# A change to a kernel

A Trainium2 kernel in raw Bass. Each change is traced through the code before it is run; then its result is given, and at the end why.

## The inputs

From the reference program:

~~~python
D_MODEL = 1024
BATCH = 1
SEQ = 512
DEPTH = 1
D_MIX = D_MODEL
DA_HEADS = 4
DA_HEAD_DIM = 64
DA_VAL_DIM = 2 * DA_HEAD_DIM
DA_QK = DA_HEADS * 2 * DA_HEAD_DIM
DA_WIDTH = DA_HEADS * DA_VAL_DIM
ML_HEADS = 4
ML_HEAD_DIM = (D_MIX - DA_WIDTH) // ML_HEADS
ML_WIDTH = ML_HEADS * ML_HEAD_DIM
ML_CONV = 4
ML_CHUNK = 64
IN_SPLITS = (DA_QK, DA_QK, DA_WIDTH, ML_WIDTH, ML_WIDTH, ML_WIDTH, ML_WIDTH, ML_HEADS, ML_HEADS)
N_IN = sum(IN_SPLITS)
MEM_LEN = 256
X_HEADS = 4
X_HEAD_DIM = D_MODEL // X_HEADS
N_GROUPS = 4
EXPERTS_PER_GROUP = 8
N_EXPERTS = N_GROUPS * EXPERTS_PER_GROUP
TOP_K = 2
D_EXPERT = 512
MOE_BLOCK = 128
Q_BLOCK = 128
ROPE_THETA = 10000.0
EPS = 1e-6
DEPTH_2 = 2
D_CONV = 512
CONV_WIDTH = 31
N_HEADS = 8
D_HEAD_OUT = 64
D_ATTN = N_HEADS * D_HEAD_OUT
D_MIX_2 = D_CONV + D_ATTN
Q_LORA = 256
KV_LORA = 128
N_IDX_HEADS = 8
D_IDX = 64
TOPK_MAX = 256
N_BUCKETS = 32
MAX_DISTANCE = 128
D_IN_PROJ = sum(SPLIT_SIZES)
_drawn_inputs = setup_inputs
def setup_inputs(seed=0):
    out = dict(first_inputs(seed))
    for name, value in second_inputs(seed + 1).items():
        if name != "x":
            out[name + "_2"] = value
    return out
def setup_inputs(seed=0):
    import zlib
    import numpy as np
    out = dict(_drawn_inputs(seed))
    spreads = {}
    factors = {'ml_conv_b': 3.072,
     'ml_norm_g': 3.132,
     'norm_x_g': 4.985,
     'norm_mem_g': 5.74,
     'b_router_group': 11.576,
     'b_router_expert': 5.286,
     'conv_b_2': 3.305,
     'conv_ln_b_2': 4.816,
     'q_norm_g_2': 3.356}
    for name, (base, spread) in spreads.items():
        noise = np.random.default_rng([zlib.crc32(name.encode()), seed]).standard_normal(out[name].shape)
        drawn = base * np.exp(spread * noise) if base else spread * noise
        out[name] = jnp.asarray(drawn.astype(out[name].dtype))
    for name, factor in factors.items():
        out[name] = (out[name] * factor).astype(out[name].dtype)
    return out
~~~

## The kernel

This version passes the check below. Parts that the changes do not touch are left out, as marked.

~~~python
import math
from contextlib import ExitStack
import numpy as np
import concourse.bass as bass
from concourse import mybir
F32 = mybir.dt.float32
U32 = mybir.dt.uint32
ALU = mybir.AluOpType
ACT = mybir.ActivationFunctionType
AX = mybir.AxisListType
T = 512
D = 1024
EPS = 1e-6
BIG = -1.0e30
TAKEN = -3.0e38
SLOTS = 5
NE = 32
CAP = 512
BLK = 64
NX = 15
def layout(fields):
    at, n = {}, 0
    for name, w in fields:
        at[name] = (n, w)
        n += w
    return at, n
CONSTS = [
    ("ident", 128), ("flip", 128), ("causal", 128), ("causalT", 128), ("ones", 128), ("swap", 128),
    ("before", 128), ("cos", 512), ("sin", 512), ("sel4", 512), ("bucket", 384), ("pad", 128),
    ("iota8", 8), ("iota32", 32), ("slotid", 8), ("high", 1), ("half", 1),
]
PARAMS = [
    ("gmix", 8), ("gx", 8), ("gmem", 8), ("subln", 1), ("lam", 256), ("mconvw", 32), ("mconvb", 8),
    ("mgate", 8), ("mnorm", 4), ("brout", 36), ("relb", 8), ("c", 8), ("rel31", 8),
] + [(n + str(l), w) for l in range(2) for n, w in (
    ("gpre", 8), ("bshift", 8), ("bscale", 8), ("convw", 124), ("convb", 4), ("lng", 4), ("lnb", 4),
    ("qg", 2), ("kvg", 1))]
C_AT, C_N = layout(CONSTS)
P_AT, P_N = layout(PARAMS)
class Queue:
    def __init__(self, eng, sem, serial):
        self.eng = eng
        self.sem = sem
        self.serial = serial
        self.n = 0
        self.seen = {}
    def wait(self, toks):
        for t in toks:
            if t is None:
                continue
            if isinstance(t, list):
                self.wait(t)
                continue
            sem, v = t
            if self.seen.get(sem.name, 0) < v:
                self.seen[sem.name] = v
                self.eng.wait_ge(sem, v)
    def __call__(self, fn, *toks, own=None):
        self.wait(toks)
        if (self.serial if own is None else own) and self.n:
            self.wait([(self.sem, self.n)])
        self.n += 1
        fn(self.eng).then_inc(self.sem, 1)
        return (self.sem, self.n)
    def plain(self, fn, *toks):
        self.wait(toks)
        fn(self.eng)
    def dma(self, fn, sem, count, *toks):
        self.wait(toks)
        if self.n:
            self.wait([(self.sem, self.n)]) if self.serial else None
        count[0] += 16
        fn(self.eng).then_inc(sem, 16)
        return (sem, count[0])
    def now(self):
        return (self.sem, self.n) if self.n else None
class Banks:
    def __init__(self, tiles):
        self.tiles = tiles
        self.free = [None] * len(tiles)
        self.held = [False] * len(tiles)
        self.at = 0
    def get(self):
        assert not all(self.held)
        i = self.at % len(self.tiles)
        while self.held[i]:
            self.at += 1
            i = self.at % len(self.tiles)
        self.at += 1
        self.held[i] = True
        return i, self.tiles[i], self.free[i]
    def release(self, i, tok):
        self.free[i] = tok
        self.held[i] = False
def build(nc, a, out, stop=None, dbg=None):
    ctx = ExitStack()
    with ctx:
        def sem(name):
            return ctx.enter_context(nc.semaphore(name))
        nfree = 53000
        arena = ctx.enter_context(nc.sbuf_tensor("arena", [128, nfree], F32))
        banks = Banks([ctx.enter_context(nc.psum_tensor(f"bank{i}", [128, 512], F32)) for i in range(8)])
        top = [0]
        def region(n):
            at = top[0]
            top[0] += n
            assert top[0] <= nfree, top[0]
            return at
        def view(at, *shape):
            n = 1
            for s in shape:
                n *= s
            v = arena[:, at:at + n]
            if len(shape) == 2:
                v = v.rearrange("p (a b) -> p a b", a=shape[0])
            elif len(shape) == 3:
                v = v.rearrange("p (a b c) -> p a b c", a=shape[0], b=shape[1])
            return v
        h3_d = nc.dram_tensor("h3_rows", [2 * T, D], F32).ap()
        y_d = nc.dram_tensor("y_rows", [2 * T, D], F32).ap()
        tab_d = nc.dram_tensor("slot_rows", [(NE + 1) * CAP, 1], U32).ap()
        u_d = nc.dram_tensor("bias_rows", [8, 384], F32).ap()
        PE = Queue(nc.tensor, sem("pe"), False)
        V = Queue(nc.vector, sem("dve"), True)
        A = Queue(nc.scalar, sem("act"), True)
        G = Queue(nc.gpsimd, sem("pool"), True)
        SP = Queue(nc.sync, sem("sp"), False)
# ... lines 128 to 132 left out
        def fetch(src, *shape):
            s = ring_next[0] % SLOTS
            ring_next[0] += 1
            dst = view(ring_at + s * 4096, *shape)
            tok = SP.dma(lambda e: e.dma_start(dst, src), ring_sem[s], ring_n[s], ring_free[s])
            return dst, tok, s
        def borrow():
            s = ring_next[0] % SLOTS
            ring_next[0] += 1
            return ring_at + s * 4096, ring_free[s], s
        def done_with(slot, tok):
            ring_free[slot] = tok
        def rows(w, k, n):
            return w.rearrange("(p k) n -> p k n", k=k)
        c_at = region(C_N)
        p_at = region(P_N)
        s_c = sem("s_c")
        n_c = [0]
        cst = view(c_at, C_N)
        prm = view(p_at, P_N)
        t_c = A.dma(lambda e: e.dma_start(cst, a["consts"]), s_c, n_c)
        t_c = A.dma(lambda e: e.dma_start(prm, a["params"]), s_c, n_c)
        def C(name, lo=0, hi=None):
            at, w = C_AT[name]
            return cst[:, at + lo:at + (w if hi is None else hi)]
        def P(name, lo=0, hi=None):
            at, w = P_AT[name]
            return prm[:, at + lo:at + (w if hi is None else hi)]
        ident = C("ident")
        X = view(region(4096), 4, 1024)
        s_x = sem("s_x")
        n_x = [0]
        t_X = SP.dma(lambda e: e.dma_start(X, a["x"].rearrange("(t p) d -> p t d", p=128)), s_x, n_x)
        HT_at = region(4096)
        HT = view(HT_at, 8, 512)
        MOD = view(region(32), 4, 8)
        CACT = view(region(8), 8)
        base = top[0]
        small_at = nfree - 600
        sm = view(small_at, 600)
        small_next = [0]
        def small(n):
            if small_next[0] + n > 600:
                small_next[0] = 0
            at = small_next[0]
            small_next[0] += n
            return sm[:, at:at + n]
        s_misc = sem("s_misc")
        n_misc = [0]
        s_out = sem("s_out")
        n_out = [0]
        def fence():
            return [PE.now(), V.now(), A.now(), G.now()]
        turn = [0]
        def evac(dst, src, *toks, eng=None):
            turn[0] += 1
            if eng is None:
                eng = "av"[turn[0] % 2]
            if eng == "v":
                return V(lambda e: e.tensor_copy(dst, src), *toks, own=False)
            return A(lambda e: e.copy(dst, src), *toks, own=False)
        def rsqrt(dst, src, scale, tok):
            n = dst.shape[1]
            t = V(lambda e: e.tensor_scalar(dst, src, scale, EPS, ALU.mult, ALU.add), tok)
            return G(lambda e: e.tensor_tensor(dst, dst, C("half").broadcast_to([128, n]), ALU.pow), t)
        def dump(name, ap, *toks):
            if dbg is not None and name in dbg:
                t = SP.dma(lambda e: e.dma_start(dbg[name], ap), s_out, n_out, *fence())
                for q in (PE, V, A, G):
                    q.wait([t])
        def norm_rows(src, nt, junk, xn, tok, free):
            ss = small(nt)
            for t in range(nt):
                tt = A(lambda e, t=t: e.activation(junk, src[:, t, :], ACT.Square, accum_out=ss[:, t:t + 1]),
                       tok, free)
            r = small(nt)
            tt = rsqrt(r, ss, 1.0 / D, tt)
            for t in range(nt):
                tt = V(lambda e, t=t: e.tensor_scalar(xn[:, t, :], src[:, t, :], r[:, t:t + 1], None, ALU.mult),
                       tt, free, own=False)
            return tt
        def to_features(xn, nt, dst, scale, bias, tok, free):
            toks = []
            for k in range(8):
                i, b, bt = banks.get()
                for t in range(nt):
                    src = xn[:, t, :].rearrange("p (q k) -> p k q", k=8)[:, k, :]
                    tp = PE_t(b[:, t * 128:(t + 1) * 128], src, ident, tok, bt, last=(t == nt - 1))
                d, s = dst[:, k, 0:nt * 128], b[:, 0:nt * 128]
                if k % 2:
                    if bias is None:
                        te = V(lambda e, k=k, d=d, s=s: e.tensor_scalar(d, s, scale[:, k:k + 1], None, ALU.mult),
                               tp, free, own=False)
                    else:
                        te = V(lambda e, k=k, d=d, s=s: e.tensor_scalar(d, s, scale[:, k:k + 1], bias[:, k:k + 1],
                                                                        ALU.mult, ALU.add), tp, free, own=False)
                else:
                    te = A(lambda e, k=k, d=d, s=s: e.activation(d, s, ACT.Identity, scale=scale[:, k:k + 1],
                                                                 bias=0.0 if bias is None else bias[:, k:k + 1]),
                           tp, free, own=False)
                banks.release(i, te)
                toks.append(te)
            return toks
        def PE_t(o, i, idn, *toks, last=True):
            if last:
                return PE(lambda e: e.transpose(o, i, idn), *toks)
            PE.plain(lambda e: e.transpose(o, i, idn), *toks)
        def mm(o, pairs, *toks, first=True, end=True, signal=True):
            PE.wait(toks)
            n = len(pairs)
            for j, (l, r) in enumerate(pairs):
                f = lambda e, j=j, l=l, r=r: e.matmul(o, l, r, start=(first and j == 0), stop=(end and j == n - 1))
                if j == n - 1 and signal:
                    return PE(f)
                PE.plain(f)
        def pipelined(steps, pace=1):
            live = []
            for s in [x for st in steps for x in [st] + [None] * (pace - 1)] + [None] * 16:
                if s is not None:
                    live.insert(0, s)
                for g in list(live):
                    if next(g, g) is g:
                        live.remove(g)
            assert not live
        def chains(*lists):
            n = max(len(c) for c in lists)
            last = [None] * len(lists)
            for i in range(n):
                for j, c in enumerate(lists):
                    for fn in c[i * len(c) // n:(i + 1) * len(c) // n]:
                        last[j] = V(fn, last[j], own=last[j] is None)
            return V.now()
        GG = [view(c_at + C_AT["cos"][0] + l * 1024, 1024) for l in range(2)]
        s_bg = sem("s_bg")
        n_bg = [0]
        t_cact = A(lambda e: e.activation(CACT, P("c"), ACT.Silu), t_c)
        mod_free = [None]
        def modulate(l, part, n, acc, *toks):
            w, tw, sl = fetch(rows(a[f"w_ada{l}"], 8, 3072)[:, :, part * 1024 + n * 512:part * 1024 + n * 512 + 512], 8, 512)
            V(lambda e: e.tensor_scalar(acc, w[:, 0, :], CACT[:, 0:1], None, ALU.mult), tw, t_cact, mod_free[0], list(toks))
            for k in range(1, 8):
                tv = V(lambda e: e.scalar_tensor_tensor(out=acc, in0=w[:, k, :], scalar=CACT[:, k:k + 1], in1=acc,
                                                        op0=ALU.mult, op1=ALU.add))
            done_with(sl, tv)
            return tv
# ... lines 278 to 285 left out
            if part == 0:
                tv = V(lambda e: e.tensor_tensor(dst, b[:, 0:8], P(f"bshift{l}"), ALU.add), tp)
            else:
                V(lambda e: e.tensor_tensor(dst, b[:, 0:8], P(f"bscale{l}"), ALU.add), tp)
                V(lambda e: e.tensor_scalar(dst, dst, 1.0, None, ALU.add))
                tv = V(lambda e: e.tensor_tensor(dst, dst, P(f"gpre{l}"), ALU.mult))
            banks.release(i, tv)
        def gate_columns(l, n, acc, bg, bp, tv, tb, t_free):
            i, b, bt = banks.get()
            tp = mm(b[:, :], [(C("ones"), acc)], tv, bt)
            mod_free[0] = tp
            V(lambda e: e.tensor_tensor(bg, bg, b[:, :], ALU.add), tp, tb)
            tv = V(lambda e: e.tensor_tensor(GG[l][:, n * 512:(n + 1) * 512], bg, bp, ALU.mult), t_free)
            banks.release(i, tv)
            return tv
        xn_at = base
        XN = view(xn_at, 4, 1024)
        junk = view(nfree - 600 - 1024, 1024)
        t = norm_rows(X, 4, junk, XN, [t_X, t_c], None)
        th = to_features(XN, 4, HT, P("gmix"), None, [t, t_c], None)
        dump("hT", HT, th)
        bar = fence()
        top[0] = base
        QT = view(region(2048), 4, 512)
        KT = view(region(2048), 4, 512)
        VV = view(region(2048), 4, 512)
        MQ = view(region(2048), 4, 512)
        MK = view(region(2048), 4, 512)
        MV = view(region(4 * 4 * 129), 4, 4, 129)
        MO = view(region(2048), 4, 512)
        GT = view(region(32), 4, 8)
        scr = top[0]
        w_in = rows(a["w_in"], 8, 3592)
        macc = view(nfree - 600 - 1024, 1024)
        mods = [(l, part, n) for l in range(2) for part in range(2) for n in range(2)]
        mod_last = []
        def next_mod():
            if mod_last:
                modulated(*mod_last.pop())
            if mods:
                l, part, n = mods.pop(0)
                tv = modulate(l, part, n, macc[:, n * 512:(n + 1) * 512], bar)
                if n == 1:
                    mod_last.append((l, part, macc, tv))
        raw_at = region(2 * 512)
        rt_at = region(2 * 512)
        for qi, dst in ((0, QT), (1, KT)):
            w, tw, sl = fetch(w_in[:, :, qi * 512:(qi + 1) * 512], 8, 512)
            for f in range(4):
                i, b, bt = banks.get()
                tp = mm(b[:, :], [(w[:, k, f * 128:(f + 1) * 128], HT[:, k, :]) for k in range(8)], tw, th, bt)
                j = (qi * 4 + f) % 2
                raw = view(raw_at + j * 512, 512)
                tmp = view(rt_at + j * 512, 512)
                te = A(lambda e, raw=raw, b=b, qi=qi: e.activation(raw, b[:, :], ACT.Copy, scale=0.125 if qi == 0 else 1.0),
                       tp, bar, V.now())
                banks.release(i, te)
                i2, b2, bt2 = banks.get()
                tp2 = mm(b2[:, :], [(C("swap"), raw)], te, bt2, bar)
                V(lambda e, tmp=tmp, b2=b2: e.tensor_tensor(tmp, b2[:, :], C("sin"), ALU.mult), tp2, own=False)
                V(lambda e, raw=raw: e.tensor_tensor(raw, raw, C("cos"), ALU.mult), te)
                tv = V(lambda e, raw=raw, tmp=tmp, f=f, dst=dst: e.tensor_tensor(dst[:, f, :], raw, tmp, ALU.add))
                banks.release(i2, tv)
            done_with(sl, tp)
            next_mod()
        t_qk = tv
        dump("QT", QT)
        dump("KT", KT)
        def token_major(w, tw, act, put, *toks):
            for t in range(4):
                i, b, bt = banks.get()
                tp = mm(b[:, :], [(act[:, k, t * 128:(t + 1) * 128], w[:, k, :]) for k in range(8)], tw, bt, *toks)
                banks.release(i, put(t, b, tp))
            return tp
        w, tw, sl = fetch(w_in[:, :, 1024:1536], 8, 512)
        tp = token_major(w, tw, HT, lambda t, b, tp: evac(VV[:, t, :], b[:, :], tp, bar))
        done_with(sl, tp)
        next_mod()
# ... lines 364 to 410 left out
        t_g = V(lambda e: e.tensor_tensor(GT, b[:, 0:32].rearrange("p (t g) -> p t g", t=4),
                                          P("mgate").unsqueeze(1).broadcast_to([128, 4, 8]), ALU.add), tp, bar)
        banks.release(i, t_g)
        next_mod()
        next_mod()
        assert not mods and not mod_last
        bar = fence()
        lam = P("lam")
        lt = small(128)
        ls = small(2)
        nlam = small(1)
        V(lambda e: e.tensor_tensor(lt.rearrange("p (a b) -> p a b", a=2),
                                    lam.rearrange("p (a c b) -> p a c b", a=2, c=2)[:, :, 0, :],
                                    lam.rearrange("p (a c b) -> p a c b", a=2, c=2)[:, :, 1, :], ALU.mult), t_c)
        t = V(lambda e: e.tensor_reduce(ls, lt.rearrange("p (a b) -> p a b", a=2), AX.X, ALU.add))
        le = small(2)
        t = A(lambda e: e.activation(le, ls, ACT.Exp), t)
        V(lambda e: e.tensor_tensor(nlam, le[:, 1:2], le[:, 0:1], ALU.subtract), t)
# ... lines 429 to 451 left out
        Y = view(HT_at, 4, 1024)
# ... lines 453 to 457 left out
        ST = view(region(128), 8, 16)
# ... lines 459 to 507 left out
        bar = fence()
        KX = view(base + 8192, 8, 256)
        VX = view(base + 10240, 2, 1024)
        M = view(base + 2048, 2, 1024)
# ... lines 512 to 520 left out
        GS = small(32)
# ... lines 522 to 524 left out
        YM = Y[:, :, 512:1024]
# ... lines 526 to 531 left out
        DN = view(region(64), 8, 8)
        em = GS[:, 16:32].rearrange("p (t h) -> p t h", t=4)
        def ml_head(h):
# ... lines 535 to 537 left out
            NB, NBM = nb[:, 0:512], nb[:, 512:1024]
# ... lines 539 to 587 left out
        bar = fence()
# ... lines 589 to 611 left out
        SQ = view(base, 4, 512)
        s4 = small(16)
        r4 = small(16)
        def per_head(yv, s):
            return V(lambda e: e.tensor_reduce(s, yv.rearrange("p t (h e) -> p t h e", h=4), AX.X, ALU.add))
        def wide(s):
            return s.rearrange("p (t h) -> p t h", t=4).unsqueeze(3).broadcast_to([128, 4, 4, 128])
        def heads(v):
            return v.rearrange("p t (h e) -> p t h e", h=4)
        YD = Y[:, :, 0:512]
# ... lines 622 to 635 left out
        YT = view(base + 4096, 8, 512)
# ... lines 637 to 665 left out
        t_X = project("w_out", YT, tys)
        dump("x1", X)
        def finish(tok):
            SP.dma(lambda e: e.dma_start(out.rearrange("(t p) d -> p t d", p=128), X), s_out, n_out, tok)
            SP.wait([(s_out, n_out[0])])
        if stop == "mixer":
            return finish(t_X)
        bar = fence()
        XN = view(base, 4, 1024)
        OT = view(base, 8, 512)
        QX = view(base + 4096, 8, 512)
        top[0] = base + 10240 + 2048
        pxs = Banks([view(region(256), 256) for _ in range(8)])
        PXT_at = region(2 * 1024)
        junk = view(region(1024), 1024)
        t = norm_rows(X, 4, junk, XN, [t_X], bar)
        th = to_features(XN, 4, HT, P("gx"), None, t, bar)
        for n in range(2):
            w, tw, sl = fetch(rows(a["w_xq"], 8, 1024)[:, :, n * 512:(n + 1) * 512], 8, 512)
# ... lines 685 to 694 left out
        XS = view(region(128), 8, 16)
        pt_toks = {}
        def x_step(h, t):
            PT = view(PXT_at + (h % 2) * 1024, 2, 512)
# ... lines 699 to 706 left out
            for u in range(2):
                te = A(lambda e: e.activation(ps[u][1], b[:, 256 * u:256 * u + 256], ACT.Exp, bias=xs[:, u:u + 1],
                                              accum_out=xs[:, 2 + u:3 + u]), tv, ps[u][2], own=False)
            banks.release(i, te)
            yield
            tr = V(lambda e: e.reciprocal(xs[:, 4:6], xs[:, 2:4]), te, own=False)
            yield
            tv = [V(lambda e: e.tensor_scalar(ps[u][1], ps[u][1], xs[:, 4 + u:5 + u], None, ALU.mult), tr, own=False)
                  for u in range(2)]
            yield
# ... lines 717 to 729 left out
            if t == 2:
                for c in range(2):
# ... lines 732 to 735 left out
                    banks.release(i, te)
                    toks_o.append(te)
                free_pt[h % 2] = tp
        pipelined([x_step(h, t) for h in range(4) for t in (0, 2)], pace=1)
        t_X = project("w_xo", OT, toks_o)
        if stop == "cross":
            return finish(t_X)
        bar = fence()
        top[0] = base
        REP = view(region(1024), 1024)
        TAB = view(region(132), 132).bitcast(U32)
        W12 = view(region(8), 2, 4)
        IDX = view(region(32), 32).bitcast(U32)
        IDY = view(region(32), 32).bitcast(U32)
        XE = view(region(16), 16).bitcast(U32)
        XR = view(region(16), 16).bitcast(U32)
        XT_ = view(region(1), 1).bitcast(U32)
        IXR = view(region(2), 2).bitcast(U32)
        IXF = view(region(2), 2)
        IXY = view(region(2), 2).bitcast(U32)
        moe_at = top[0]
        XN = view(region(4096), 4, 1024)
        junk = view(region(1024), 1024)
        s_g = sem("s_g")
        n_g = [0]
        s_h3 = sem("s_h3")
        n_h3 = [0]
        s_tab = sem("s_tab")
        n_tab = [0]
        t_rep = SP.dma(lambda e: e.dma_start(REP, a["gffn"].broadcast_to([128, 1024])), s_g, n_g, bar)
        t = V(lambda e: e.memset(TAB, 2 * T), bar)
        SP.dma(lambda e: e.dma_start(tab_d.rearrange("(p c) o -> p (c o)", p=128), TAB), s_tab, n_tab, t)
        t_tab = (s_tab, n_tab[0])
        t = norm_rows(X, 4, junk, XN, [t_X], bar)
        for tt in range(4):
            t = V(lambda e: e.tensor_tensor(XN[:, tt, :], XN[:, tt, :], REP, ALU.mult), t_rep)
        for j in range(2):
            t_h3 = SP.dma(lambda e: e.dma_start(h3_d[j * T:(j + 1) * T, :].rearrange("(t p) d -> p t d", p=128), XN),
                          s_h3, n_h3, t)
        toks = []
        for k in range(8):
            i, b, bt = banks.get()
            for tt in range(4):
                tp = PE_t(b[:, tt * 128:(tt + 1) * 128], XN[:, tt, :].rearrange("p (q k) -> p k q", k=8)[:, k, :], ident,
                          t, bt, last=(tt == 3))
            te = evac(HT[:, k, :], b[:, :], tp)
            banks.release(i, te)
            toks.append(te)
        w, tw, sl = fetch(rows(a["w_router"], 8, 36), 8, 36)
        i, b, bt = banks.get()
        for tt in range(4):
            tp = mm(b[:, tt * 36:(tt + 1) * 36], [(HT[:, k, tt * 128:(tt + 1) * 128], w[:, k, :]) for k in range(8)],
                    tw, toks, bt)
        done_with(sl, tp)
        LG = view(region(144), 4, 36)
        t = V(lambda e: e.tensor_tensor(LG, b[:, 0:144].rearrange("p (t g) -> p t g", t=4),
                                        P("brout").unsqueeze(1).broadcast_to([128, 4, 36]), ALU.add), tp)
        banks.release(i, t)
        GP = view(region(32), 4, 8)
        GM = view(region(32), 4, 8)
        GI = view(region(32), 4, 8).bitcast(U32)
        gif = view(region(4), 4)
        gw = view(region(4), 4)
        GE = view(region(16), 4, 4)
        OHG = view(region(16), 4, 4)
        EL = view(region(32), 4, 8)
        ELT = view(region(32), 4, 8)
        EM = view(region(32), 4, 8)
        EI = view(region(32), 4, 8).bitcast(U32)
        EID = view(region(8), 2, 4)
        ex = view(region(4), 4)
        dn4 = view(region(4), 4)
        AH = view(region(256), 8, 32)
        AS = view(region(128), 4, 32)
        PP = view(region(256), 8, 32)
        DST = view(region(8), 8)
        DSTU = view(region(8), 8).bitcast(U32)
        SIDU = view(region(8), 8).bitcast(U32)
        CN = view(region(32), 32)
        NB = view(region(32), 32)
        NT = view(region(32), 32)
        CU = view(region(32), 32)
        XC = view(region(NX * 32), NX, 32)
        xe = view(region(16), 16)
        xb = view(region(16), 16)
        TR = view(region(128), 128)
        TF = view(region(128), 128)
# ... lines 823 to 827 left out
        V(lambda e: e.tensor_copy(gif, GI[:, :, 0]))
        t = V(lambda e: e.tensor_tensor(GE, LG[:, :, 0:4], GM[:, :, 0:1].broadcast_to([128, 4, 4]), ALU.subtract))
        t = A(lambda e: e.activation(GE, GE, ACT.Exp), t)
        V(lambda e: e.tensor_reduce(gw, GE, AX.X, ALU.add), t)
        V(lambda e: e.reciprocal(gw, gw))
        V(lambda e: e.tensor_tensor(OHG, C("iota8", 0, 4).unsqueeze(1).broadcast_to([128, 4, 4]),
                                    gif.unsqueeze(2).broadcast_to([128, 4, 4]), ALU.is_equal))
        for g in range(4):
            o = EL if g == 0 else ELT
            V(lambda e: e.tensor_tensor(o, LG[:, :, 4 + 8 * g:12 + 8 * g], OHG[:, :, g:g + 1].broadcast_to([128, 4, 8]),
                                        ALU.mult))
            if g:
# ... lines 840 to 853 left out
        eid8 = EID.rearrange("p j t -> p (j t)")
        V(lambda e: e.tensor_tensor(AH, C("iota32").unsqueeze(1).broadcast_to([128, 8, 32]),
                                    eid8.unsqueeze(2).broadcast_to([128, 8, 32]), ALU.is_equal))
        t = V(lambda e: e.tensor_tensor(AS, AH[:, 0:4, :], AH[:, 4:8, :], ALU.add))
        i, b, bt = banks.get()
        for tt in range(4):
            mm(b[:, tt * 32:(tt + 1) * 32], [(C("ones") if q < tt else C("before"), AS[:, q, :]) for q in range(tt + 1)],
               t, bt)
        tp = mm(b[:, 128:160], [(C("ones"), AS[:, q, :]) for q in range(4)])
        V(lambda e: e.tensor_tensor(PP.rearrange("p (j t) e -> p j (t e)", j=2),
                                    b[:, 0:128].unsqueeze(1).broadcast_to([128, 2, 128]),
                                    AH.rearrange("p (j t) e -> p j (t e)", j=2), ALU.mult), tp)
        V(lambda e: e.tensor_reduce(DST, PP, AX.X, ALU.add))
        V(lambda e: e.scalar_tensor_tensor(out=DST, in0=eid8, scalar=float(CAP), in1=DST, op0=ALU.mult, op1=ALU.add))
        V(lambda e: e.tensor_copy(DSTU, DST))
        t_dst = V(lambda e: e.tensor_copy(SIDU, C("slotid")))
        t = V(lambda e: e.tensor_copy(CN, b[:, 128:160]))
        banks.release(i, t)
        V(lambda e: e.tensor_scalar(NB, CN, float(BLK), None, ALU.is_gt))
        for lim in range(2 * BLK, CAP, BLK):
            V(lambda e: e.scalar_tensor_tensor(out=NB, in0=CN, scalar=float(lim), in1=NB, op0=ALU.is_gt, op1=ALU.add))
        V(lambda e: e.memset(NT, 0.0))
        V(lambda e: e.tensor_tensor_scan(CU, NB, NT, 0.0, ALU.add, ALU.add))
        V(lambda e: e.tensor_copy(XT_, CU[:, 31:32]))
        turns = C("iota32", 0, NX)
        V(lambda e: e.tensor_tensor(XC, CU.unsqueeze(1).broadcast_to([128, NX, 32]),
                                    turns.unsqueeze(2).broadcast_to([128, NX, 32]), ALU.is_le))
        xe = xe[:, 0:NX]
        xb = xb[:, 0:NX]
        V(lambda e: e.tensor_reduce(xe, XC, AX.X, ALU.add))
        V(lambda e: e.tensor_tensor(XC, XC, NB.unsqueeze(1).broadcast_to([128, NX, 32]), ALU.mult))
        V(lambda e: e.tensor_reduce(xb, XC, AX.X, ALU.add))
        V(lambda e: e.tensor_tensor(xb, turns, xb, ALU.subtract))
        V(lambda e: e.tensor_scalar(xb, xb, 1.0, None, ALU.add))
        V(lambda e: e.scalar_tensor_tensor(out=xb, in0=xe, scalar=float(CAP // BLK), in1=xb, op0=ALU.mult, op1=ALU.add))
        V(lambda e: e.tensor_scalar(xb, xb, float(NE * CAP // BLK), None, ALU.min))
        V(lambda e: e.tensor_copy(XR[:, 0:NX], xb))
        V(lambda e: e.tensor_scalar(xe, xe, NE - 1.0, None, ALU.min))
        t_xe = V(lambda e: e.tensor_copy(XE[:, 0:NX], xe))
        s_sc = sem("s_sc")
        n_sc = [0]
        for q in range(8):
            G.dma(lambda e: e.indirect_dma_start(
                out=tab_d, out_offset=bass.IndirectOffsetOnAxis(ap=DSTU[:, q:q + 1], axis=0),
                in_=SIDU[:, q:q + 1], in_offset=None), s_sc, n_sc, t_tab, t_dst)
        t_sc = (s_sc, n_sc[0])
        t = SP.dma(lambda e: e.dma_start(TR[0:32, :].bitcast(U32), tab_d[0:NE * CAP, :].rearrange(
            "(e s) o -> e (s o)", e=NE)[:, 0:128]), s_tab, n_tab, t_sc)
        V(lambda e: e.tensor_copy(TF[0:32, :], TR[0:32, :].bitcast(U32)), t)
        V(lambda e: e.tensor_scalar(TR[0:32, 0:64], TF[0:32, 0:64], 2.0, None, ALU.mult))
        t = V(lambda e: e.tensor_scalar(TR[0:32, 64:128], TF[0:32, 0:64], 2.0, 1.0, ALU.mult, ALU.add))
        i, b, bt = banks.get()
        PE_t(b[0:64, 0:32], TF[0:32, 0:64], ident[0:32, 0:32], t, bt, last=False)
        tp = PE_t(b[:, 32:64], TR[0:32, :], ident[0:32, 0:32])
        V(lambda e: e.tensor_copy(IDX[0:64, :], b[0:64, 0:32]), tp)
        t_idx = V(lambda e: e.tensor_copy(IDY, b[:, 32:64]))
        banks.release(i, t_idx)
        bar = fence()
        top[0] = moe_at
        xg_at = region(2 * 1024)
        xt_at = region(2 * 512)
        hs_at = region(2 * 512)
        ht_at = region(2 * 256)
        yb_at = region(2 * 512)
        s_xg = [sem("s_xg0"), sem("s_xg1")]
# ... lines 919 to 932 left out
        def w_block(name, e, k):
            return a[name][e].rearrange("(p k) n -> p k n", k=k)
        def gather(q, idx, *toks):
            j = q % 2
            return G.dma(lambda e: e.indirect_dma_start(
                out=view(xg_at + j * 1024, 1024)[0:BLK, :], out_offset=None, in_=h3_d,
                in_offset=bass.IndirectOffsetOnAxis(ap=idx, axis=0), bounds_check=2 * T - 1, oob_is_err=False),
                s_xg[j], n_xg[j], free_x[j], list(toks))
        def block_up(q, w1s, w3s, tg_):
# ... lines 942 to 965 left out
        def block_down(q, w2s, th_, idy):
# ... lines 967 to 982 left out
                            first=(k == 0), end=(k == 3), signal=(k == 3 and n == 1))
            te = evac(yb, b[:, :], tp, sc_done[j], eng="a")
            banks.release(i, te)
            done_with(sl2, tp)
            ht_free[j] = tp
            sc_done[j] = G.dma(lambda e: e.indirect_dma_start(
                out=y_h, out_offset=bass.IndirectOffsetOnAxis(ap=idy, axis=0), in_=yb, in_offset=None,
                bounds_check=4 * T - 1, oob_is_err=False), s_ys[j], n_ys[j], te)
        macc = view(region(512), 512)
        BG = view(region(512), 512)
        BP = view(region(512), 512)
        i, b, bt = banks.get()
        tp = mm(b[0:8, 0:384], [(P("relb")[0:32, :], C("bucket")[0:32, :])], bt)
        UR = BG[:, 0:384]
        t_u = V(lambda e: e.tensor_copy(UR[0:8, :], b[0:8, 0:384]), tp, bar)
        banks.release(i, t_u)
        s_u = sem("s_u")
        n_u = [0]
        t_ud = SP.dma(lambda e: e.dma_start(u_d, UR[0:8, :]), s_u, n_u, t_u)
        gates = [(l, n) for l in range(2) for n in range(2)]
        gate_last = []
        gate_free = [[t_ud, bar]]
        def next_gate():
            if gate_last:
                l, n, tv = gate_last.pop()
                gate_free[0] = gate_columns(l, n, macc, BG, BP, tv, (s_bg, n_bg[0]), t_u)
            elif gates:
                l, n = gates.pop(0)
                for dst, name in ((BG, "b_gate"), (BP, "g_post")):
                    SP.dma(lambda e: e.dma_start(dst, a[name + str(l)][:, n * 512:(n + 1) * 512].broadcast_to([128, 512])),
                           s_bg, n_bg, gate_free[0])
                gate_last.append((l, n, modulate(l, 2, n, macc, bar)))
        g_tok = [gather(0, IDX[0:BLK, 0:1], t_idx, t_h3), gather(1, IDX[0:BLK, 1:2])]
        th_prev = None
        for e_ in range(NE):
            tu = block_up(e_, w_block("w1", e_, 8), w_block("w3", e_, 8), g_tok[e_ % 2])
            if e_ + 2 < NE:
                g_tok[e_ % 2] = gather(e_ + 2, IDX[0:BLK, e_ + 2:e_ + 3])
            if e_:
                block_down(e_ - 1, w_block("w2", e_ - 1, 4), th_prev, IDY[:, e_ - 1:e_])
            th_prev = tu
            if e_ % 3 == 1:
                next_gate()
        block_down(NE - 1, w_block("w2", NE - 1, 4), th_prev, IDY[:, NE - 1:NE])
        w1r = a["w1"].rearrange("e (p k) n -> e p k n", k=8)
        w3r = a["w3"].rearrange("e (p k) n -> e p k n", k=8)
        w2r = a["w2"].rearrange("e (p k) n -> e p k n", k=4)
        tabr = tab_d.rearrange("(u s) o -> u s o", s=BLK)
        queues = [PE, V, A, G, SP]
        counted = list(zip(ring_sem, ring_n))
        t_ys = list(sc_done)
# ... lines 1034 to 1036 left out
        for x_ in range(NX):
            before = [q.n for q in queues]
            dmas_before = [n[0] for _, n in counted]
            seen = [dict(q.seen) for q in queues]
            with nc.If(total > x_):
                ev = nc.sync.value_load(XE[0:1, x_:x_ + 1], min_val=0, max_val=NE - 1)
                rv = nc.sync.value_load(XR[0:1, x_:x_ + 1], min_val=0, max_val=NE * CAP // BLK)
                for h in range(2):
                    t = SP.dma(lambda e: e.dma_start(IXR[64 * h:64 * h + 64, 0:1],
                                                     tabr[bass.ds(rv, 1), :, :].rearrange("u s o -> (u s) o")),
                               s_xi, n_xi, t_sc, G.now(), sc_done)
                V(lambda e: e.tensor_copy(IXF[:, 0:1], IXR[:, 0:1]), t)
                V(lambda e: e.tensor_scalar(IXF[:, 0:1], IXF[:, 0:1], 2.0, C("high"), ALU.mult, ALU.add))
                t = V(lambda e: e.tensor_copy(IXY[:, 0:1], IXF[:, 0:1]), sc_done)
                tgx = gather(x_, IXR[0:BLK, 0:1], t)
                wv = [w[bass.ds(ev, 1)].rearrange("e p k n -> (e p) k n") for w in (w1r, w3r, w2r)]
                tu = block_up(x_, wv[0], wv[1], tgx)
                block_down(x_, wv[2], tu, IXY[:, 0:1])
                SP.wait([PE.now(), V.now(), sc_done])
            with nc.Else():
                for q, n0 in zip(queues, before):
                    if q.n > n0:
                        q.eng.wait_ge(q.sem, n0)
                        q.eng.sem_inc(q.sem, q.n - n0)
                for (sem_, n), n0 in zip(counted, dmas_before):
                    if n[0] > n0:
                        SP.eng.wait_ge(sem_, n0)
                        SP.eng.sem_inc(sem_, n[0] - n0)
            for q, was in zip(queues, seen):
                q.seen = was
        bar = fence()
        top[0] = moe_at
        Y01 = [view(region(4096), 4, 1024) for _ in range(2)]
        junk = view(region(1024), 1024)
        s_yl = [sem(f"s_yl{t}") for t in range(4)]
        n_yl = [[0] for _ in range(4)]
        t_rep = SP.dma(lambda e: e.dma_start(REP, a["gfinal"].broadcast_to([128, 1024])), s_g, n_g, bar)
        t_y = []
        for t in range(4):
            for j in range(2):
                lo = j * T + t * 128
                ty = SP.dma(lambda e: e.dma_start(Y01[j][:, t, :], y_d[lo:lo + 128, :]), s_yl[t], n_yl[t], bar, t_ys)
            t_y.append(ty)
        XN2 = view(base + 2048 + 4096, 4, 1024)
        xs1 = view(region(8), 8)
        t_xn = []
        t_X = []
        rs1 = []
        def final_norm(t, n):
            ta = A(lambda e: e.activation(junk, X[:, t, :], ACT.Square, accum_out=xs1[:, n * 4 + t:n * 4 + t + 1]),
                   V.now(), own=False)
            return rsqrt(xs1[:, n * 4 + t:n * 4 + t + 1], xs1[:, n * 4 + t:n * 4 + t + 1], 1.0 / D, ta)
        def first_part(t):
            for j in range(2):
                V(lambda e: e.scalar_tensor_tensor(out=X[:, t, :], in0=Y01[j][:, t, :], scalar=W12[:, j, t:t + 1],
                                                   in1=X[:, t, :], op0=ALU.mult, op1=ALU.add), t_y[t])
            if stop != "moe":
                rs1.append(final_norm(t, 0))
        def second_part(t):
            V(lambda e: e.scalar_tensor_tensor(out=X[:, t, :], in0=X[:, t, :], scalar=xs1[:, t:t + 1], in1=REP,
                                               op0=ALU.mult, op1=ALU.mult), rs1[t], t_rep)
            rs1.append(final_norm(t, 1))
        def third_part(t):
            t_xn.append(V(lambda e: e.tensor_scalar(XN2[:, t, :], X[:, t, :], xs1[:, 4 + t:5 + t], None, ALU.mult),
                          rs1[4 + t]))
        for t in range(6):
# ... lines 1103 to 1106 left out
            if stop != "moe" and t >= 2:
                third_part(t - 2)
        t_X = V.now()
        if stop in ("moe", "first"):
            return finish(t_X)
        bar = fence()
        top[0] = base
        TB = view(region(2048), 8, 256)
        GA_GC = region(4096)
        YT2 = view(GA_GC, 8, 512)
        GC = view(GA_GC, 4, 512)
        GA = view(GA_GC + 2048, 4, 512)
        YC = view(region(2048), 4, 512)
        PADC = view(region(4 * 542), 4, 542)
        CQ = view(region(1024), 2, 512)
        KV = view(region(512), 512)
        KVT = view(region(512), 4, 128)
        KI = view(region(512), 512)
        WI = view(region(32), 4, 8)
        MADD = view(region(2048), 4, 512)
        QI_at = region(2048)
        QI = view(QI_at, 4, 512)
        QQ = view(HT_at, 8, 512)
        t1_at = region(2 * 512)
        t2_at = region(2 * 512)
        M8 = view(region(24), 3, 8)
        region_ds = region(128)
        jk_at = base + 2048 + 4096 + 2048 + 4 * 542
        xn2_at = base + 2048 + 4096
        XN = view(xn2_at, 4, 1024)
        junk = view(t1_at, 1024)
        FH = view(QI_at, 8, 256)
        s_fh = sem("s_fh")
        n_fh = [0]
        t = SP.dma(lambda e: e.dma_start(FH, bass.AP(u_d.tensor, 0, [[1, 128], [384, 8], [1, 256]])), s_fh, n_fh, bar,
                   t_ud)
        for g in range(4):
            i, b, bt = banks.get()
            for q in range(2):
                tp = mm(b[:, q * 256:(q + 1) * 256], [(C("flip"), FH[:, 2 * g + q, :])], t, bt)
            for q in range(2):
                t_tb = V(lambda e: e.tensor_scalar(TB[:, 2 * g + q, :], b[:, q * 256:(q + 1) * 256],
                                                   P("rel31", 2 * g + q, 2 * g + q + 1), None, ALU.subtract), tp, bar)
            banks.release(i, t_tb)
        s_ki = sem("s_ki")
        n_ki = [0]
        def inverse_root(dst, src, scale, *toks):
            V(lambda e: e.tensor_scalar(dst, src, scale, EPS, ALU.mult, ALU.add), *toks)
            t = A(lambda e: e.activation(dst, dst, ACT.Sqrt), V.now())
            return V(lambda e: e.reciprocal(dst, dst), t)
        def norm_tile(t, tok, *free):
            ss = small(1)
            r = small(1)
            ta = A(lambda e: e.activation(junk, X[:, t, :], ACT.Square, accum_out=ss), tok, list(free))
            tr = rsqrt(r, ss, 1.0 / D, ta)
            return V(lambda e: e.tensor_scalar(XN[:, t, :], X[:, t, :], r, None, ALU.mult), tr, list(free), own=False)
        def layer(l, t_xn):
            th = to_features(XN, 4, HT, MOD[:, 2 * l + 1, :], MOD[:, 2 * l, :], t_xn, fence())
            bar = fence()
            w_in2 = rows(a[f"w2_in{l}"], 8, 2504)
            V(lambda e: e.memset(PADC[:, :, 0:30], 0.0), bar)
            tmp = Banks([view(t1_at, 512), view(t1_at + 512, 512), view(t2_at, 512), view(t2_at + 512, 512)])
            tmp.free = [bar] * 4
            def feat(w, lo, m=128):
                return [(w[:, k, lo:lo + m], HT[:, k, :]) for k in range(8)]
            wu, twu, slu = fetch(w_in2[:, :, 0:512], 8, 512)
            wg, twg, slg = fetch(w_in2[:, :, 512:1024], 8, 512)
            def glu_products(f):
                iu, bu, btu = banks.get()
                mm(bu[:, :], feat(wu, f * 128), twu, btu, th)
                ig, bg, btg = banks.get()
                return iu, bu, ig, bg, mm(bg[:, :], feat(wg, f * 128), twg, btg)
            def glu_gate(f, iu, bu, ig, bg, tp):
                it, sg, tt = tmp.get()
                ta = A(lambda e: e.activation(sg, bg[:, :], ACT.Sigmoid), tp, tt)
                banks.release(ig, ta)
                tv = V(lambda e: e.tensor_tensor(PADC[:, f, 30:542], sg, bu[:, :], ALU.mult), ta)
                tmp.release(it, tv)
                banks.release(iu, tv)
            cw = P(f"convw{l}")
            def conv_taps(f):
                yc, x = YC[:, f, :], PADC[:, f, :]
                ops = [lambda e: e.tensor_scalar(yc, x[:, 0:512], cw[:, f * 31:f * 31 + 1], P(f"convb{l}", f, f + 1),
                                                 ALU.mult, ALU.add)]
                for j in range(1, 31):
                    ops.append(lambda e, j=j: e.scalar_tensor_tensor(
                        out=yc, in0=x[:, j:j + 512], scalar=cw[:, f * 31 + j:f * 31 + j + 1], in1=yc,
                        op0=ALU.mult, op1=ALU.add))
                return ops
# ... lines 1196 to 1203 left out
            for f in range(3):
# ... lines 1205 to 1208 left out
                banks.release(i, te)
                t_raw.append(te)
            i, b, bt = banks.get()
            tp = mm(b[0:72, :], feat(w, 384, 72), bt)
# ... lines 1213 to 1216 left out
            for t in range(4):
                tp = PE_t(b[:, t * 8:(t + 1) * 8], KI[64:72, t * 128:(t + 1) * 128], ident[64:72, 64:72], te, bt,
                          last=(t == 3))
            t_ki = [te, SP.dma(lambda e: e.dma_start(KI[64:128, :], KI[0:64, :]), s_ki, n_ki, te, tp)]
            t_wi = A(lambda e: e.activation(WI, b[:, 0:32].rearrange("p (t h) -> p t h", t=4), ACT.Copy,
                                            scale=512 ** -0.5), tp, bar)
# ... lines 1223 to 1225 left out
            for srcs, g, n in groups:
                for src in srcs:
                    it, sq, tt = tmp.get()
                    sqs.append((it, sq, A(lambda e: e.activation(sq, src, ACT.Square), tt)))
            sums = []
# ... lines 1231 to 1265 left out
            def index_scores(t):
                nk = (t + 1) * 128
                S = MADD[:, t, 0:nk]
# ... lines 1269 to 1287 left out
            def best_keys(t):
                nk = (t + 1) * 128
                S = MADD[:, t, 0:nk]
                m8 = M8[:, t - 1, :]
                ops = [lambda e: e.tensor_tensor(S[:, nk - 128:nk], S[:, nk - 128:nk], C("causal"), ALU.add)]
                for r_ in range(16):
                    ops.append(lambda e: e.max(m8, S))
                    ops.append(lambda e: e.match_replace(S, m8, S, TAKEN))
                ops.append(lambda e: e.tensor_scalar(S, S, -2.0e38, BIG, ALU.is_gt, ALU.mult))
                return ops
# ... lines 1298 to 1318 left out
            def conv_out(t_yc):
                w, tw, sl = fetch(a[f"w_pw2{l}"].rearrange("(k p) n -> p k n", p=128), 4, 512)
                for f in range(4):
                    i, b, bt = banks.get()
                    tp = mm(b[:, :], [(w[:, k, f * 128:(f + 1) * 128], YC[:, k, :]) for k in range(4)], tw, t_yc, bt)
                    t_y1 = V(lambda e: e.tensor_tensor(GC[:, f, :], GC[:, f, :], b[:, :], ALU.mult), tp, t_gate)
                    banks.release(i, t_y1)
                done_with(sl, tp)
                return t_y1, tp
            wq, twq, slq = fetch(a[f"w_uq{l}"].rearrange("(k p) n -> p k n", p=128), 2, 1024)
            def queries(h0, h1):
                for h in range(h0, h1):
                    i, b, bt = banks.get()
                    tp = mm(b[:, :], [(wq[:, k, h * 128:(h + 1) * 128], CQ[:, k, :]) for k in range(2)], twq, bt)
                    t = A(lambda e: e.activation(QQ[:, h, :], b[:, :], ACT.Copy, scale=128 ** -0.5), tp, t_proj)
                    banks.release(i, t)
                return t, tp
# ... lines 1336 to 1367 left out
            DS = view(region_ds, 8, 16)
# ... lines 1369 to 1476 left out
        t_X, t_xn = layer(0, t_xn)
        if stop == "layer0":
            return finish(t_X)
        t_X, _ = layer(1, t_xn)
        finish(t_X)
def bucket_of(n):
    n = np.maximum(n, 0)
    nf = np.maximum(n, 1).astype(np.float32)
    ratio = np.log(nf / np.float32(16)) / np.float32(math.log(8.0))
    large = 16 + (ratio * np.float32(16)).astype(np.int32)
    return np.where(n < 16, n, np.minimum(large, 31))
def constants():
    c = np.zeros((128, C_N), np.float32)
    def put(name, v):
        at, w = C_AT[name]
        v = np.asarray(v, np.float32)
        c[:v.shape[0], at:at + v.shape[1]] = v
# ... lines 1494 to 1509 left out
    put("iota8", np.tile(np.arange(8), (128, 1)))
    put("iota32", np.tile(np.arange(32), (128, 1)))
# ... lines 1512 to 1515 left out
def kernel(**inputs):
    import concourse.bacc as _bacc
    from concourse.bass_utils import run_bass_kernel_spmd as _run
    arrays = arrange(inputs)
    nc = _bacc.Bacc("TRN2", target_bir_lowering=False, num_devices=1)
    aps = {n: nc.dram_tensor("in_" + n, v.shape, mybir.dt.from_np(v.dtype), kind="ExternalInput").ap()
           for n, v in arrays.items()}
    out = nc.dram_tensor("out_0", (T, D), F32, kind="ExternalOutput").ap()
    build(nc, aps, out)
    r = _run(nc, [{"in_" + n: v for n, v in arrays.items()}], core_ids=[0])
    return r.results[0]["out_0"].reshape(1, T, D)
# ... lines 1527 to 1529 left out
    def put(name, v):
        at, w = P_AT[name]
        prm[:v.shape[0], at:at + w] = v
    def cols(v, k=8):
        return v.reshape(128, k)
    def chunks(v, k):
        return v.reshape(k, 128).transpose(1, 0)
    def every(v):
        return np.broadcast_to(v.reshape(1, -1), (128, v.size))
# ... lines 1539 to 1583 left out
~~~

## The check

Each version is built for the chip and then run in the instruction-level simulator with its race detector on. The run must end, and the outputs must be finite and agree with the reference within bounds. A version can fail by a data race, a semaphore race, a deadlock, NaN or inf, wrong values, a read of memory that it has not written, or a refusal by the build. The simulator fills memory that was never written with NaN and refuses most reads of bytes that still belong to an earlier tile.

## Change 1, to the kernel above

~~~diff
--- before.py
+++ after.py
@@ -26,8 +26,8 @@
     return at, n
 CONSTS = [
     ("ident", 128), ("flip", 128), ("causal", 128), ("causalT", 128), ("ones", 128), ("swap", 128),
-    ("before", 128), ("cos", 512), ("sin", 512), ("sel4", 512), ("bucket", 384), ("pad", 128),
-    ("iota8", 8), ("iota32", 32), ("slotid", 8), ("high", 1), ("half", 1),
+    ("before", 128), ("iota8", 8), ("iota32", 32), ("slotid", 8), ("high", 1), ("half", 1),
+    ("cos", 512), ("sin", 512), ("sel4", 512), ("bucket", 384), ("pad", 128),
 ]
 PARAMS = [
     ("gmix", 8), ("gx", 8), ("gmem", 8), ("subln", 1), ("lam", 256), ("mconvw", 32), ("mconvb", 8),
@@ -150,7 +150,8 @@
         n_c = [0]
         cst = view(c_at, C_N)
         prm = view(p_at, P_N)
-        t_c = A.dma(lambda e: e.dma_start(cst, a["consts"]), s_c, n_c)
+        c_first = C_AT["cos"][0]
+        t_c = A.dma(lambda e: e.dma_start(cst[:, 0:c_first], a["consts"][:, 0:c_first]), s_c, n_c)
         t_c = A.dma(lambda e: e.dma_start(prm, a["params"]), s_c, n_c)
         def C(name, lo=0, hi=None):
             at, w = C_AT[name]
@@ -160,9 +161,9 @@
             return prm[:, at + lo:at + (w if hi is None else hi)]
         ident = C("ident")
         X = view(region(4096), 4, 1024)
-        s_x = sem("s_x")
-        n_x = [0]
-        t_X = SP.dma(lambda e: e.dma_start(X, a["x"].rearrange("(t p) d -> p t d", p=128)), s_x, n_x)
+        s_x = [sem(f"s_x{t}") for t in range(4)]
+        t_x = [SP.dma(lambda e: e.dma_start(X[:, t, :], a["x"][t * 128:(t + 1) * 128, :]), s_x[t], [0])
+               for t in range(4)]
         HT_at = region(4096)
         HT = view(HT_at, 8, 512)
         MOD = view(region(32), 4, 8)
@@ -301,7 +302,15 @@
         xn_at = base
         XN = view(xn_at, 4, 1024)
         junk = view(nfree - 600 - 1024, 1024)
-        t = norm_rows(X, 4, junk, XN, [t_X, t_c], None)
+        x_ss = small(4)
+        t = []
+        for q in range(4):
+            ta = A(lambda e: e.activation(junk, X[:, q, :], ACT.Square, accum_out=x_ss[:, q:q + 1]), t_x[q])
+            tr = rsqrt(x_ss[:, q:q + 1], x_ss[:, q:q + 1], 1.0 / D, [ta, t_c])
+            t.append(V(lambda e: e.tensor_scalar(XN[:, q, :], X[:, q, :], x_ss[:, q:q + 1], None, ALU.mult), tr,
+                       own=False))
+        s_c2 = sem("s_c2")
+        t_c2 = A.dma(lambda e: e.dma_start(cst[:, c_first:], a["consts"][:, c_first:]), s_c2, [0])
         th = to_features(XN, 4, HT, P("gmix"), None, [t, t_c], None)
         dump("hT", HT, th)
         bar = fence()
@@ -342,7 +351,7 @@
                 banks.release(i, te)
                 i2, b2, bt2 = banks.get()
                 tp2 = mm(b2[:, :], [(C("swap"), raw)], te, bt2, bar)
-                V(lambda e, tmp=tmp, b2=b2: e.tensor_tensor(tmp, b2[:, :], C("sin"), ALU.mult), tp2, own=False)
+                V(lambda e, tmp=tmp, b2=b2: e.tensor_tensor(tmp, b2[:, :], C("sin"), ALU.mult), tp2, t_c2, own=False)
                 V(lambda e, raw=raw: e.tensor_tensor(raw, raw, C("cos"), ALU.mult), te)
                 tv = V(lambda e, raw=raw, tmp=tmp, f=f, dst=dst: e.tensor_tensor(dst[:, f, :], raw, tmp, ALU.add))
                 banks.release(i2, tv)
@@ -762,15 +771,15 @@
         n_h3 = [0]
         s_tab = sem("s_tab")
         n_tab = [0]
-        t_rep = SP.dma(lambda e: e.dma_start(REP, a["gffn"].broadcast_to([128, 1024])), s_g, n_g, bar)
+        t_rep = A.dma(lambda e: e.dma_start(REP, a["gffn"].broadcast_to([128, 1024])), s_g, n_g, bar)
         t = V(lambda e: e.memset(TAB, 2 * T), bar)
-        SP.dma(lambda e: e.dma_start(tab_d.rearrange("(p c) o -> p (c o)", p=128), TAB), s_tab, n_tab, t)
+        A.dma(lambda e: e.dma_start(tab_d.rearrange("(p c) o -> p (c o)", p=128), TAB), s_tab, n_tab, t)
         t_tab = (s_tab, n_tab[0])
         t = norm_rows(X, 4, junk, XN, [t_X], bar)
         for tt in range(4):
             t = V(lambda e: e.tensor_tensor(XN[:, tt, :], XN[:, tt, :], REP, ALU.mult), t_rep)
         for j in range(2):
-            t_h3 = SP.dma(lambda e: e.dma_start(h3_d[j * T:(j + 1) * T, :].rearrange("(t p) d -> p t d", p=128), XN),
+            t_h3 = A.dma(lambda e: e.dma_start(h3_d[j * T:(j + 1) * T, :].rearrange("(t p) d -> p t d", p=128), XN),
                           s_h3, n_h3, t)
         toks = []
         for k in range(8):
@@ -897,7 +906,7 @@
                 out=tab_d, out_offset=bass.IndirectOffsetOnAxis(ap=DSTU[:, q:q + 1], axis=0),
                 in_=SIDU[:, q:q + 1], in_offset=None), s_sc, n_sc, t_tab, t_dst)
         t_sc = (s_sc, n_sc[0])
-        t = SP.dma(lambda e: e.dma_start(TR[0:32, :].bitcast(U32), tab_d[0:NE * CAP, :].rearrange(
+        t = A.dma(lambda e: e.dma_start(TR[0:32, :].bitcast(U32), tab_d[0:NE * CAP, :].rearrange(
             "(e s) o -> e (s o)", e=NE)[:, 0:128]), s_tab, n_tab, t_sc)
         V(lambda e: e.tensor_copy(TF[0:32, :], TR[0:32, :].bitcast(U32)), t)
         V(lambda e: e.tensor_scalar(TR[0:32, 0:64], TF[0:32, 0:64], 2.0, None, ALU.mult))
@@ -998,7 +1007,7 @@
         banks.release(i, t_u)
         s_u = sem("s_u")
         n_u = [0]
-        t_ud = SP.dma(lambda e: e.dma_start(u_d, UR[0:8, :]), s_u, n_u, t_u)
+        t_ud = A.dma(lambda e: e.dma_start(u_d, UR[0:8, :]), s_u, n_u, t_u)
         gates = [(l, n) for l in range(2) for n in range(2)]
         gate_last = []
         gate_free = [[t_ud, bar]]
@@ -1138,7 +1147,7 @@
         FH = view(QI_at, 8, 256)
         s_fh = sem("s_fh")
         n_fh = [0]
-        t = SP.dma(lambda e: e.dma_start(FH, bass.AP(u_d.tensor, 0, [[1, 128], [384, 8], [1, 256]])), s_fh, n_fh, bar,
+        t = A.dma(lambda e: e.dma_start(FH, bass.AP(u_d.tensor, 0, [[1, 128], [384, 8], [1, 256]])), s_fh, n_fh, bar,
                    t_ud)
         for g in range(4):
             i, b, bt = banks.get()
~~~

### Trace

1. The hunks, in order.
 - `CONSTS`: cos, sin, sel4, bucket and pad move behind the small fields.
 - Constants load: only columns below `c_first` are loaded first, on `s_c`.
 - X load: one DMA becomes four, on `s_x0`..`s_x3`; the first binding of `t_X` goes.
 - First norm: a loop over q uses `x_ss` (4 columns), `junk` and XN; then the second constants DMA runs on `s_c2`.
 - Rotary: the sin multiply also waits for `t_c2`.
 - MoE head: REP, TAB and the two h3 stores move from SP to A (`s_g`, `s_tab`, `s_h3`).
 - TR load, `t_ud` store and FH load move from SP to A.

2. Layout. Seven fields of 128 give 896; 8+32+8+1+1 = 50 more put cos at 946. Cos, sin, sel4, bucket and pad take 512+512+512+384+128 = 2048, so `C_N` = 2994, the same total as before. `GG` takes 2 × 1024 from `C_AT["cos"][0]`, which is 946..2994 and ends exactly at the end of the constants. It does not run into the params. The small fields high, half, iota and slotid lie below 946, so the GG writes never cover them. The printed uses go through `C(name)`; `constants` fills through `put` and `C_AT`, though part of it is left out.

3. First constants DMA. `s_c` goes 16, then 32 with the params, and `t_c` is 32. Both DMAs share a semaphore, but every wait is for the full 32, which the Trainium skill accepts as proof that both landed. ident, ones, swap, before and half are all in this part.

4. X load. Each `[0]` is a fresh list, so each token is (s_x{t}, 16). `X[:, t, :]` is 128 × 1024, and the source rows t*128..t*128+127 match the old `(t p) d` mapping. Lambdas run inside the call, so t is the right value. Destination ranges are disjoint.

5. Who still needs the old `t_X`? The printed lines next bind it at `t_X = project("w_out", YT, tys)` and read it only afterwards. The body of `project` is left out; whether it names `t_X` itself cannot be seen, and no printed line suggests it. A later write of X on V is ordered behind all four loads, because V has waited for `tr` of each q, which follows `ta`, which waited for `t_x[q]`.

6. Norm loop, q = 0. A waits s_x0 ≥ 16, writes junk and x_ss column 0. In `rsqrt` V waits `ta` and `t_c`, scales in place and increments. G waits for that V token and reads `C("half")`. Does G lack a wait on `t_c`? Its V token comes from an instruction issued after V waited s_c ≥ 32, so the order carries over. V then waits for G and scales X into XN.
 q = 1: A is serial, so the second junk write waits for the first. V's in-place scale touches column 1 and waits for V's own count. The `own=False` write follows a G token, and its scalar therefore comes after completion. q = 3 is alike. The statistic is written by A, rewritten by V, then by G, each with a cross-engine wait, so no stale same-engine read of the kind the Trainium skill warns of arises.

7. Consumers of XN. `to_features(..., [t, t_c])` passes a nested list; `Queue.wait` recurses into lists, so PE waits for the last V token. P("gmix") is covered: PE waited `t_c`, and the A and V evacuations wait for `tp`.

8. Small ring. Four columns are taken instead of eight, so later allocations start four lower. `lt` (128), `GS` (32) and the others keep their order; whether the ring wraps cannot be totalled because lines are left out, but total use falls. Nothing printed sets a fixed address inside it.

9. Second constants DMA. A waits for its own count, then issues columns 946..2993 on `s_c2`, value 16. Nothing has touched those bytes. First printed reader: the sin multiply on V, with `tp2` and `t_c2`. The cos multiply lacks the token; does it race? It is the next V instruction, V's stream already stopped at s_c2 ≥ 16, so it is behind the landing.
 sel4 has no printed reader. After f = 0, the next `raw` activation waits `V.now()`, which comes after `t_c2`, and PE waits for it, so PE and A inherit the order. The bucket read is in the MoE phase, after several fences. The GG write waits `t_u`, taken after PE's bucket read, and V itself waited `t_c2`.

10. REP and TAB on A. `t_rep` waits bar, value s_g 16. The later gfinal load on SP raises the same semaphore to 32 from another queue. Could it help meet the wait for 16? V passed `t_rep` before its multiplies, and SP waits a later `bar` containing `V.now()`, so the increments do not mix. TAB: A waits the memset, s_tab 16; G waits `t_tab` before the scatters.

11. h3 stores. A waits the last REP multiply; s_h3 reaches 32 and `t_h3` is that. The first gather waits for it before reading `h3_d` and before overwriting XN's bytes at `moe_at`. A's later writes there come through the gathered data, as far as `block_up`, partly left out, shows.

12. TR load. A waits `t_sc` = 8 × 16 = 128; s_tab goes to 32, with the 16 already consumed through G. V waits 32. Does A stalling here close a cycle? Each token waited for belongs to an instruction emitted earlier, so all waits point backwards in emission order. That excludes a deadlock.

13. Waits SP lost. SP formerly waited `t_sc` and `t_u` before the dynamic loop. Inside each If, `IXR` loads list `t_sc` themselves. If that wait is skipped in the Else branch, the restored `seen` makes the next If emit it again. For `value_load(XE...)`, SP waited `gate_free[0] = [t_ud, bar]` in the first gate load; `bar` there follows `t_xe`. Lines 1034 to 1036, near the total's load, are left out. The BG load overwriting UR still waits for `t_ud`.

14. `t_ud` and FH on A. The UR store waits `t_u`, s_u 16. FH waits bar and `t_ud`; its source is DRAM and its destination SBUF, and plain DMAs without a cast are allowed on the ACT queue. A's `seen` is the restored dictionary, and the own-count wait is emitted afresh when needed. The Else branch balances A's semaphore only for A instructions; no moved DMA lies inside the If.

15. Weighing. No certain fault appears. The riskiest access is the unguarded use of the late constants: cos is closed by `tp2, t_c2` on the V instruction just before, and later engines by `V.now()` in the raw activation. Next is the removed `t_X`, closed in print by its rebinding at `project`; some doubt stays with unprinted lines. The forecast is a pass.

Verdict before the run: it passes the check (chance of passing: 88 in 100).

### Result

The version passed the check.

## Why change 1 passed

A near version read memory that it had not written, or went out of bounds:

~~~text
RuntimeError: Attempt to read data for sbuf tensor arena (id: 6) accessed memory that's uninitialized
~~~

From that version to this one:

~~~diff
--- before.py
+++ after.py
@@ -27,6 +27,6 @@
 CONSTS = [
     ("ident", 128), ("flip", 128), ("causal", 128), ("causalT", 128), ("ones", 128), ("swap", 128),
-    ("before", 128), ("cos", 512), ("sin", 512), ("sel4", 512), ("bucket", 384), ("pad", 128),
-    ("iota8", 8), ("iota32", 32), ("slotid", 8), ("high", 1), ("half", 1),
+    ("before", 128), ("iota8", 8), ("iota32", 32), ("slotid", 8), ("high", 1), ("half", 1),
+    ("cos", 512), ("sin", 512), ("sel4", 512), ("bucket", 384), ("pad", 128),
 ]
 PARAMS = [
~~~

The first load stops at `c_first = C_AT["cos"][0]`, so everything read before the second load must lie in front of cos. The earliest at risk is `C("half")`: in the new norm loop, `rsqrt` has G read it; that call stands before `t_c2 = A.dma(...)` in the code, and G's read waits for no token of the second load.

In the old order seven fields of 128 put cos at 896, and cos to pad fill 896..2943. iota8, iota32, slotid and high follow, and half is column 2993. A load of columns 0..895 leaves half unwritten. The near version differs only in this order, and its message reports a read of uninitialised bytes in `arena`. The message names no instruction; the pow operand `C("half")` is the likely first such read.

In the new order the 50 small columns take 896..945, cos starts at 946, and half is column 945, inside the first load. `[ta, t_c]` makes V wait for `s_c` at 32, and G follows V's token. The moved fields are guarded separately: the sin multiply waits for `t_c2`, and the cos multiply follows it on V. The rule comes from the code and the message: a byte must be loaded before its first reader.

The trace in hindsight. The forecast was right. Steps 2, 3 and 6 decided it: cos at 946, "half are all in this part", and G's read ordered behind V's wait for `s_c` at 32. Recounted: 7 × 128 = 896, plus 50 is 946, plus 2048 is 2994.
Step 15 called the late cos access the riskiest; the near version's run shows that the field order protecting half was at least as fragile, though step 3 had closed it.
Steps 5, 8, 11 and 13 touched left-out lines (`project`, the small ring, `block_up`, the load of the total). The pass settles for the simulator that, on the paths it executed, no unseen line lacked the old `t_X` or a wait that SP lost. Nothing of this was run on a chip.

To carry over. When one load of a packed table is split at a named field, recompute every field's column and check that each field read before the second load lies below the split. Then find the wait that covers the first reader of each part.
